# A change to a kernel

A Trainium2 kernel in raw Bass. Each change is traced through the code before it is run; then its result is given, and at the end why.

## The inputs

From the reference program:

~~~python
D_MODEL = 1024
BATCH = 1
SEQ = 512
DEPTH = 1
HEAD_DIM = 64
ROPE_THETA = 10000.0
Q_BLOCK = 128
A_HEADS = 8
A_WIDTH = A_HEADS * HEAD_DIM
A_KV_RANK = 128
A_IDX_HEADS = 4
A_IDX_DIM = 64
A_TOPK_MAX = 256
B_HEADS = 8
B_GROUPS = 2
B_REP = B_HEADS // B_GROUPS
B_WIDTH = B_HEADS * HEAD_DIM
B_KV_WIDTH = B_GROUPS * HEAD_DIM
B_CMP_STRIDE = 16
B_CMP_LEN = 2 * B_CMP_STRIDE
B_CMP_HIDDEN = 256
B_SLC_LEN = 64
B_SLC_TOP = 16
B_WINDOW = 512
D_FF = 2816
MIX_IN_WIDTH = (A_WIDTH + A_KV_RANK + A_IDX_HEADS * A_IDX_DIM + A_IDX_DIM + A_IDX_HEADS
                + B_WIDTH + 6 * B_KV_WIDTH + 3 * B_HEADS + 2 * D_MODEL)
N_MOD = 9
ALPHA = (2.0 * DEPTH) ** 0.25
BETA = (8.0 * DEPTH) ** -0.25
LN_EPS = 1e-5
NEG = -1e30
FORCE_BONUS = 1e4
kernel_name = "hybrid_dsa_nsa_macaron_deepnorm_adaln"
_drawn_inputs = setup_inputs
def setup_inputs(seed: int = 0) -> dict:
    key = jax.random.key(seed)
    ks = jax.random.split(key, 32)
    L = DEPTH
    def w(k, shape, fan_in, scale=1.0):
        return jax.random.normal(k, (L,) + shape, jnp.float32) * (scale * fan_in ** -0.5)
    def gain(k, n):
        return 1.0 + 0.02 * jax.random.normal(k, (L, n), jnp.float32)
    def bias(k, shape):
        return 0.02 * jax.random.normal(k, (L,) + shape, jnp.float32)
    D = D_MODEL
    return {
        "x": jax.random.normal(ks[0], (BATCH, SEQ, D), jnp.float32),
        "c": jax.random.normal(ks[1], (BATCH, D), jnp.float32),
        "w_ada": w(ks[2], (D, N_MOD * D), D),
        "b_ada": bias(ks[3], (N_MOD * D,)),
        "ffn1_w_in": w(ks[4], (D, 2 * D_FF), D),
        "ffn1_w_out": w(ks[5], (D_FF, D), D_FF, BETA),
        "ln1_g": gain(ks[6], D),
        "ln1_b": bias(ks[7], (D,)),
        "w_mix_in": w(ks[8], (D, MIX_IN_WIDTH), D),
        "kv_norm_g": gain(ks[9], A_KV_RANK),
        "w_kv_up": w(ks[10], (A_KV_RANK, 2 * HEAD_DIM), A_KV_RANK),
        "cmp_pe_k": 0.1 * jax.random.normal(ks[11], (L, B_CMP_LEN, HEAD_DIM), jnp.float32),
        "cmp_w1_k": w(ks[12], (B_CMP_LEN * HEAD_DIM, B_CMP_HIDDEN), B_CMP_LEN * HEAD_DIM),
        "cmp_w2_k": w(ks[13], (B_CMP_HIDDEN, HEAD_DIM), B_CMP_HIDDEN),
        "cmp_pe_v": 0.1 * jax.random.normal(ks[14], (L, B_CMP_LEN, HEAD_DIM), jnp.float32),
        "cmp_w1_v": w(ks[15], (B_CMP_LEN * HEAD_DIM, B_CMP_HIDDEN), B_CMP_LEN * HEAD_DIM),
        "cmp_w2_v": w(ks[16], (B_CMP_HIDDEN, HEAD_DIM), B_CMP_HIDDEN),
        "w_br_a": w(ks[17], (A_WIDTH, D), A_WIDTH),
        "w_br_b": w(ks[18], (B_WIDTH, D), B_WIDTH),
        "w_mix_out": w(ks[19], (D, D), D, BETA),
        "ln2_g": gain(ks[20], D),
        "ln2_b": bias(ks[21], (D,)),
        "ffn2_w_in": w(ks[22], (D, 2 * D_FF), D),
        "ffn2_w_out": w(ks[23], (D_FF, D), D_FF, BETA),
        "ln3_g": gain(ks[24], D),
        "ln3_b": bias(ks[25], (D,)),
    }
def setup_inputs(seed=0):
    import zlib
    import numpy as np
    out = dict(_drawn_inputs(seed))
    spreads = {}
    factors = {'b_ada': 4.503,
     'ln1_g': 2.684,
     'ln1_b': 2.769,
     'kv_norm_g': 8.0,
     'cmp_pe_k': 8.0,
     'cmp_w1_k': 3.404,
     'cmp_w2_k': 3.312,
     'cmp_pe_v': 8.0,
     'ln2_g': 7.89,
     'ln2_b': 7.405,
     'ln3_g': 8.082,
     'ln3_b': 8.003}
    for name, (base, spread) in spreads.items():
        noise = np.random.default_rng([zlib.crc32(name.encode()), seed]).standard_normal(out[name].shape)
        drawn = base * np.exp(spread * noise) if base else spread * noise
        out[name] = __import__('jax').numpy.asarray(drawn.astype(out[name].dtype))
    for name, factor in factors.items():
        out[name] = (out[name] * factor).astype(out[name].dtype)
    return out
~~~

## The kernel

This version passes the check below. Parts that the changes do not touch are left out, as marked.

~~~python
from contextlib import ExitStack
import concourse.bass as bass
from concourse import mybir
F32 = mybir.dt.float32
F32R = mybir.dt.float32r
BF16 = mybir.dt.bfloat16
ACT = mybir.ActivationFunctionType
ALU = mybir.AluOpType
AX = mybir.AxisListType.X
P = 128
S = 512
D = 1024
DC = D // P
FF = 2816
FC = FF // P
HD = 64
QB = S // P
NH = 8
HC = NH * HD // P
NI = 4
TOPK = S // 4
ALPHA = 2.0 ** 0.25
EPS = 1e-5
NEG = -1e30
TAKEN = -3e38
NMOD = 9
NADA = NMOD * DC
NC = 31
CW = 32
CL2 = 16
UW = DC * P
OUT_UNITS = 3
FFN_UNITS = 2 * FC + OUT_UNITS * DC
MIX0 = FFN_UNITS
N_ROPE = 12
N_MIX = 18
N_GATE = 2 * DC
G0 = MIX0 + N_MIX
BR0 = G0 + N_GATE
MO0 = BR0 + DC
FFN2 = MO0 + DC
UNITS = FFN2 + FFN_UNITS
RAW = 4
SPLIT = 2
CREDIT = 2
ADA_FIRST = 2 * DC
ADA_LATE = ADA_FIRST + 2 * FC
ADA_RING = 2
TURN_LAG, VALUE_LAG, SUM_LAG, CUT_LAG = 7, 9, 10, 11
PROBS, FACTORS = 8, 8
ADA_WITH = [[ADA_LATE + 2 * c, ADA_LATE + 2 * c + 1] if c < 4 else [ADA_LATE + 4 + c] for c in range(DC)]
V_BADA, V_LN, V_KVG = 0, NADA, NADA + 6 * DC
V_N = V_KVG + 1
C_ID, C_CAUSAL, C_CMP, C_VALID = 0, P, 2 * P, 2 * P + QB * CW
C_N = C_VALID + QB
M_W2K, M_W2V, M_WK, M_WV, M_PEK, M_PEV = 0, 256, 384, 512, 576, 608
M_N = 640
def batch(q):
    return max(1, S // (P * (q + 1)))
def schedule():
    items = []
    for q in range(QB):
        items += [("a", q, h) for h in range(0, NH, batch(q))]
        items.append(("c", q, 0))
        for g in range(2):
            items += [(kind, q, h) for kind in "sw" for h in range(4 * g, 4 * g + 4, batch(q))]
    return items
def decoder_layer(nc, x_t, c_row, w_ada_t, vecs, consts, rope_tab, small_w, cmp_w1, stream, out):
# ... lines 69 to 84 left out
    with ctx:
        def sb(name, shape, dt=F32, stack=ctx):
            return stack.enter_context(nc.sbuf_tensor(name, shape, dt))
        def sem(name):
            return ctx.enter_context(nc.semaphore(name))
        xa = sb("xa", [P, DC, S])
        raw = [sb(f"raw{i}", [P, UW]) for i in range(RAW)]
        w_hi = [sb(f"w_hi{i}", [P, UW], F32R) for i in range(SPLIT)]
        w_lo = [sb(f"w_lo{i}", [P, UW], F32R) for i in range(SPLIT)]
        tmp = [sb(f"tmp{i}", [P, S]) for i in range(8)]
# ... lines 95 to 129 left out
            h_hi = sb("h_hi", [P, FC, S], F32R, use_ffn)
            h_lo = sb("h_lo", [P, FC, S], F32R, use_ffn)
# ... lines 132 to 156 left out
            hid_k = sb("hid_k", [P, 2, 2, CW], F32, early)
            hid_v = sb("hid_v", [P, 2, 2, 4, CW], F32, early)
            cs_tab = sb("cs_tab", [P, 2, S], F32, early)
            acc = [sb(f"acc{q}", [P, P * (q + 1)], F32, early) for q in range(1, QB)]
        k_hi = sb("k_hi", [P, 5, S], F32R)
        k_lo = sb("k_lo", [P, 5, S], F32R)
        q_cut = [sb(f"q_cut{m}", [P, NH, P], F32R) for m in range(2)]
        probs = [tmp[i] for i in (0, 1, 2, 5, 7)] + [sb(f"probs{i}", [P, S]) for i in range(PROBS - 5)]
        bank = [ctx.enter_context(nc.psum_tensor(f"bank{i}", [P, S], F32)) for i in range(8)]
        ident = con[:, C_ID:C_ID + P]
        causal = con[:, C_CAUSAL:C_CAUSAL + P]
        cmp_mask = con[:, C_CMP:C_VALID].rearrange("p (q c) -> p q c", q=QB)
        cos, sin = cs_tab[:, 0, :], cs_tab[:, 1, :]
# ... lines 170 to 177 left out
        hi_ready, lo_ready = sem("hi_ready"), sem("lo_ready")
        units_done = sem("units_done")
        consts_ready = sem("consts_ready")
        c_ready, ada_done = sem("c_ready"), sem("ada_done")
        silu_done, hmul_done, hh_done, h_ready = sem("silu_done"), sem("hmul_done"), sem("hh_done"), sem("h_ready")
# ... lines 183 to 207 left out
        key_pieces = [(0, k_a[:, :], slice(0, P), slice(0, P))]
        for g in range(2):
            for at in (0, HD):
                for n in range(2):
                    rows = slice(g * HD, (g + 1) * HD)
                    key_pieces.append((1 + 2 * n + g, roped[rows, 6 + n, :], rows, slice(at, at + HD)))
        def query_pieces(m, q):
            pieces = []
            for r in range(2):
                rows = slice(r * HD, (r + 1) * HD)
                src = roped[rows, (2, 8)[m]:(2, 8)[m] + 4, q * P:(q + 1) * P]
                heads = slice(r, NH, 2) if m == 0 else slice(r * 4, r * 4 + 4)
                other = slice((1 - r) * HD, (2 - r) * HD)
                pieces.append((src, q_cut[m][rows, heads, :], q_cut[m][other, heads, :]))
            return pieces
        def pair_heads(tile, q, t):
            heads = max(2, batch(q))
            apart = S if batch(q) == 1 else P * (q + 1)
            return tile[:, :heads * apart].rearrange("p (h k) -> p h k", h=heads)[:, :, t * P:(t + 1) * P]
        def branch_gate(kind, q, h, heads):
            at = NH * "csw".index(kind) + h
            return gb[:, q, at:at + heads]
        def y_cut(tile, r):
            q, x = r // 4, r % 2
            return tile[r % 4 // 2][:, 2 * x:2 * x + 2, q * P:(q + 1) * P]
        block = ctx.enter_context(nc.Block())
        @block.sync
        def _(sp):
            def load_unit(slot, u):
                src = stream[bass.ts(u, 1), :, :].rearrange("a p n -> (a p) n")
                sp.dma_start(raw[slot][:, :], src).then_inc(raw_loaded[slot], 16)
            def load_ada(slot, b):
                src = w_ada_t[bass.ts(b, 1), :, :].rearrange("a p n -> (a p) n")
                sp.dma_start(ada[slot][:, :], src).then_inc(ada_loaded[slot], 16)
            def units(first, count, with_ada=False):
                with sp.Fori(0, count // RAW) as it:
                    for k in range(RAW):
                        sp.wait_ge(lo_ready, it * RAW + (first + k - RAW + 1))
                        load_unit((first + k) % RAW, it * RAW + (first + k))
                        if with_ada:
                            sp.wait_ge(ada_done, it * RAW + (ADA_FIRST + k - ADA_RING + 1))
                            load_ada(k % ADA_RING, it * RAW + (ADA_FIRST + k))
            sp.dma_start(c_act[:, :], c_row.partition_broadcast(P)).then_inc(c_loaded, 16)
# ... lines 251 to 288 left out
        def _(pool):
# ... lines 290 to 298 left out
            def centre(p):
                pool.wait_ge(mean_ready, p + 1)
                for k in range(DC):
                    nc.gpsimd.tensor_tensor(xa[:, k, :], xa[:, k, :], tmp[2][:, :], ALU.subtract).then_inc(centred, 1)
# ... lines 303 to 310 left out
            def queries_lo(m, q):
                for r, (src, hi, lo) in enumerate(query_pieces(m, q)):
                    pool.wait_ge(q_hi_done, 4 * q + 2 * m + r + 1)
                    nc.gpsimd.tensor_tensor(lo, src, hi.bitcast(F32), ALU.subtract).then_inc(q_ready, 1)
                    pool.wait_ge(q_ready, 4 * q + 2 * m + r + 1)
# ... lines 316 to 323 left out
            for i, (kind, q, h) in enumerate(items):
# ... lines 325 to 331 left out
                else:
                    nc.gpsimd.tensor_tensor(p, p, fac[:, i % FACTORS, :heads].unsqueeze(2).to_broadcast([P, heads, width]),
                                            ALU.mult).then_inc(scaled, 1)
                if q + 1 < QB and i in (last_a[q], last_b[q]):
                    pool.wait_ge(scaled, i + 1)
# ... lines 337 to 340 left out
        def _(pe):
            def unit(u, slot, groups):
                pe.wait_ge(lo_ready, u + 1)
                at = 0
                for psum, x_hi, x_lo, chunks, first, last in groups:
                    for n, k in enumerate(chunks):
                        w = slice(at * P, (at + 1) * P)
                        one, end = first and n == 0, last and n == len(chunks) - 1
                        nc.tensor.matmul(psum, w_hi[slot][:, w], x_hi[:, k, :], start=one, stop=False)
                        nc.tensor.matmul(psum, w_hi[slot][:, w], x_lo[:, k, :], start=False, stop=False)
                        mm = nc.tensor.matmul(psum, w_lo[slot][:, w], x_hi[:, k, :], start=False, stop=end)
                        at += 1
                mm.then_inc(units_done, 1)
            def first_pair(u, psums, ready, count, x_hi=u_hi, x_lo=u_lo):
                pe.wait_ge(lo_ready, u + 2)
                for k in range(DC):
                    pe.wait_ge(ready, count + k + 1)
                    w = slice(k * P, (k + 1) * P)
                    for i, psum in enumerate(psums):
                        slot = (u + i) % SPLIT
                        nc.tensor.matmul(psum, w_hi[slot][:, w], x_hi[:, k, :], start=k == 0, stop=False)
                        nc.tensor.matmul(psum, w_hi[slot][:, w], x_lo[:, k, :], start=False, stop=False)
                        mm = nc.tensor.matmul(psum, w_lo[slot][:, w], x_hi[:, k, :], start=False, stop=k == DC - 1)
                        if k == DC - 1:
                            mm.then_inc(units_done, 1)
            def ffn(f, u0, phase):
                def hidden(j, u, jj):
                    pe.wait_ge(silu_done, j + 1)
                    unit(u, 0, [(bank[2 * jj][:, :], u_hi, u_lo, range(DC), True, True)])
                    pe.wait_ge(hmul_done, j + 1)
                    unit(u + 1, 1, [(bank[2 * jj + 1][:, :], u_hi, u_lo, range(DC), True, True)])
                pe.wait_ge(silu_done, FC * f + 1)
                pe.wait_ge(hmul_done, FC * f + 1)
                first_pair(u0, (bank[0][:, :], bank[1][:, :]), u_ready, phase * DC)
                hidden(FC * f + 1, u0 + 2, 1)
                with pe.Fori(0, FC // 2 - 1) as it:
                    for jj in range(2):
                        hidden(it * 2 + (FC * f + 2 + jj), it * 4 + (u0 + 4 + 2 * jj), jj)
                def output(it, cc, last=False):
                    pe.wait_ge(z_done, it * 2 + (2 * DC * f + cc + 1))
                    for n in range(OUT_UNITS):
                        ks = range(8 * n, min(8 * n + 8, FC))
                        u = it * (2 * OUT_UNITS) + (u0 + 2 * FC + cc * OUT_UNITS + n)
                        pe.wait_ge(h_ready, FC * f + ks[-1] + 1)
                        if last and n == OUT_UNITS - 1:
                            stats(phase, "sums")
                        unit(u, (cc * OUT_UNITS + n) % SPLIT,
                             [(bank[4 + cc][:, :], h_hi, h_lo, ks, n == 0, n == OUT_UNITS - 1)])
                with pe.Fori(0, DC // 2 - 1) as it:
                    for cc in range(2):
                        output(it, cc)
                for cc in range(2):
                    output(DC // 2 - 1, cc, last=cc == 1)
                stats(phase, "last chunk")
            def stats(p, part):
                for n in range(2):
                    if part == "sums":
                        pe.wait_ge(*((added_done, (DC - 1) * (p + 1)) if n else (sum_ready, p + 1)))
                        of = tmp[4 + n][:, :]
                    elif n == 0:
# ... lines 401 to 422 left out
            def gate_chunk(b, c):
                u = G0 + b
                if c == 0:
                    pe.wait_ge(gate_done, b + 1)
                    pe.wait_ge(lo_ready, u + 1)
                slot, w = u % SPLIT, slice(c * P, (c + 1) * P)
                nc.tensor.matmul(bank[6 + b % 2][:, :], w_hi[slot][:, w], u_hi[:, c, :], start=c == 0, stop=False)
                nc.tensor.matmul(bank[6 + b % 2][:, :], w_hi[slot][:, w], u_lo[:, c, :], start=False, stop=False)
                mm = nc.tensor.matmul(bank[6 + b % 2][:, :], w_lo[slot][:, w], u_hi[:, c, :], start=False, stop=c == DC - 1)
                if c == DC - 1:
                    mm.then_inc(units_done, 1)
            def hidden_layer(t, chunk):
                pe.wait_ge(cmp_in_ready, 4 * (t + 1))
                for hc in range(2):
                    for l in range(CL2):
                        mm = nc.tensor.matmul(bank[t][:, hc * 64:hc * 64 + 2 * NC], w1[:, t, l, hc * P:(hc + 1) * P],
                                              cmp_in[t][:, l, :, :].rearrange("p g i -> p (g i)"),
                                              start=l == 0, stop=l == CL2 - 1)
                        if l % 4 == 3:
                            gate_chunk(chunk // DC, chunk % DC)
                            chunk += 1
                mm.then_inc(hid_done, 1)
# ... lines 445 to 514 left out
            def turns(i):
                kind, q, h = items[i]
                if i >= 2:
                    pe.wait_ge(t_read, i - 1)
                pe.wait_ge(scaled, i + 1)
                for t in range(2 if kind == "c" else batch(q) * (q + 1)):
                    tr = nc.tensor.transpose(bank[3 + i % 2][:, t * P:(t + 1) * P], probs[i % PROBS][:, t * P:(t + 1) * P], ident)
                tr.then_inc(t_done, 1)
# ... lines 523 to 577 left out
        def _(act):
            def copy(to, of, scale=1.0):
                return nc.scalar.activation(to, of, ACT.Copy, scale=scale)
            def hi_at(base, it, per, n):
                u = base + n
                act.wait_ge(raw_loaded[u % RAW], it * (16 * per // RAW) + 16 * (u // RAW + 1))
                act.wait_ge(units_done, it * per + (u + 1))
                copy(w_hi[u % SPLIT][:, :], raw[u % RAW][:, :]).then_inc(hi_ready, 1)
            def unit_hi(u):
                if u < UNITS:
                    act.wait_ge(raw_loaded[u % RAW], 16 * (u // RAW + 1))
                    act.wait_ge(units_done, u + 1)
                    copy(w_hi[u % SPLIT][:, :], raw[u % RAW][:, :]).then_inc(hi_ready, 1)
            def inputs(p, ready):
                def hi(k):
                    act.wait_ge(ub_ready, p * DC + k + 1)
                    copy(u_hi[:, k, :], ub[k % 4][:, :]).then_inc(uh_ready, 1)
                for k in range(DC):
                    act.wait_ge(t_ready, p * DC + k + 1)
                    if k >= 4:
                        act.wait_ge(u_ready, p * DC + k - 3)
                    scale, shift = ready(k)
                    nc.scalar.activation(ub[k % 4][:, :], xa[:, k, :], ACT.Identity, scale=scale, bias=shift)\
                        .then_inc(ub_ready, 1)
                    if k:
                        hi(k - 1)
                    if p == 0 and 3 <= k < 5:
                        unit_hi(k - 3)
                hi(DC - 1)
            def squares(z0, u0, per, residual):
                for c in range(DC):
                    late = per - 1 if c == DC - 1 else per
                    scale, shift = residual(c)
                    nc.scalar.activation(xa[:, c, :], xa[:, c, :], ACT.Identity, scale=scale, bias=shift)\
                        .then_inc(xa_ready, 1)
                    for n in range(late):
                        unit_hi(u0 + c * per + n + 2)
                    act.wait_ge(z_done, CREDIT + z0 + c + 1)
                    if c >= 2:
                        act.wait_ge(added_done, z0 // DC * (DC - 1) + c - 1)
                    nc.scalar.activation(tmp[6 + c % 2][:, :], xa[:, c, :], ACT.Square).then_inc(sq_done, 1)
            def norm(p, next_unit):
                unit_hi(next_unit)
                act.wait_ge(stats_done, 2 * p + 1)
                copy(tmp[2][:, :], bank[6][:, :]).then_inc(mean_ready, 1)
                nc.scalar.activation(tmp[3][:, :], bank[6][:, :], ACT.Square).then_inc(mean2_ready, 1)
                nc.scalar.activation(warm[:, :], warm[:, :], ACT.Sqrt)
                act.wait_ge(var_ready, p + 1)
                nc.scalar.activation(tmp[3][:, :], tmp[3][:, :], ACT.Sqrt).then_inc(std_ready, 1)
            def ffn(f, u0, residual):
                with act.Fori(0, FC // 2) as it:
                    for jj in range(2):
                        j = it * 2 + (FC * f + jj)
                        hi_at(u0, it, 4, 2 * jj + 2)
                        act.wait_ge(units_done, it * 4 + (u0 + 2 * jj + 1 + CREDIT))
                        nc.scalar.activation(tmp[jj][:, :], bank[2 * jj][:, :], ACT.Silu).then_inc(silu_done, 1)
                        hi_at(u0, it, 4, 2 * jj + 3)
                        act.wait_ge(hmul_done, j + (CREDIT + 1))
                        act.wait_ge(consts_ready, 1)
                        copy(h_hi[:, bass.ts(it * 2 + jj, 1), :], tmp[2 + jj][:, :].unsqueeze(1)).then_inc(hh_done, 1)
                squares(2 * DC * f, u0 + 2 * FC, OUT_UNITS, residual)
            act.sem_inc(silu_done, CREDIT)
            act.sem_inc(mix_evac, CREDIT)
            act.sem_inc(gate_done, CREDIT)
            act.wait_ge(c_loaded, 16)
            nc.scalar.activation(c_act[:, :], c_act[:, :], ACT.Silu).then_inc(c_ready, 1)
            inputs(0, lambda k: (aff[:, 0, k:k + 1], mod[:, k:k + 1]))
            ffn(0, 0, lambda c: (ALPHA, 0.0))
            act.wait_ge(consts_ready, 8)
            norm(0, MIX0 + 1)
            inputs(1, lambda k: (aff[:, 0, k:k + 1], aff[:, 1, k:k + 1]))
            def swap(to, of, rows):
                for r in range(0, rows, 64):
                    copy(to[r:r + 32, :], of[r + 32:r + 64, :])
                    last = copy(to[r + 32:r + 64, :], of[r:r + 32, :])
                return last
            act.wait_ge(units_done, CREDIT + MIX0)
            for b in range(2):
                unit_hi(MIX0 + b + 2)
                act.wait_ge(units_done, CREDIT + MIX0 + b + 1)
                if b == 0:
                    copy(small[:, :], bank[0][:, :])
                    swap(tmp[2], bank[0], HD).then_inc(mix_evac, 1)
                else:
                    copy(kvl[:, :], bank[1][:, :])
                    nc.scalar.activation(kvsq[:, :], bank[1][:, :], ACT.Square).then_inc(mix_evac, 1)
            with act.Fori(0, N_ROPE // 4) as it:
                for b in range(4):
                    hi_at(MIX0 + 2, it, 4, b + 2)
                    act.wait_ge(units_done, it * 4 + (MIX0 + 2 + b + 1 + CREDIT))
                    act.wait_ge(consts_ready, 1)
                    act.wait_ge(rope_done, it * 4 + (b + 1))
                    copy(tmp[b % 2][:, :], bank[b % 2][:, :])
                    swap(tmp[2 + b % 2], bank[b % 2], P).then_inc(mix_evac, 1)
            for n, to in ((14, kc), (15, vc), (16, vs_t), (17, vw_t)):
                unit_hi(MIX0 + n + 2)
                act.wait_ge(units_done, CREDIT + MIX0 + n + 1)
                if n == 14:
                    act.wait_ge(rope_done, 13)
                    copy(tmp[0][:, :], bank[0][:, :])
                    swap(tmp[2], bank[0], P).then_inc(mix_evac, 1)
                else:
                    copy(to[:, :], bank[n % 2][:, :]).then_inc(mix_evac, 1)
            act.wait_ge(ms_done, 1)
            nc.scalar.activation(kvsq[:, :], bank[2][:, :], ACT.Sqrt, bias=eps[:, :]).then_inc(kv_std, 1)
            act.wait_ge(small_turned, 1)
            turned = bank[3][:, :].rearrange("p (q f) -> p q f", q=QB)
            copy(wi[:, :, :], turned[:, :, HD:HD + NI], scale=NI ** -0.5).then_inc(small_read, 1)
            nc.scalar.activation(gb[:, :, :], turned[:, :, HD + NI:HD + NI + 3 * NH], ACT.Sigmoid).then_inc(small_read, 1)
            def gate(b):
                act.wait_ge(units_done, G0 + b + 1 + CREDIT)
                nc.scalar.activation(gates[:, b, :], bank[6 + b % 2][:, :], ACT.Sigmoid).then_inc(gate_done, 1)
            act.wait_ge(consts_ready, 10)
            def hidden(t):
                act.wait_ge(hid_done, t + 1)
                for hc in range(2):
                    hid = bank[t][:, hc * 64:hc * 64 + 2 * NC].rearrange("p (g i) -> p g i", g=2)
                    if t == 0:
                        nc.scalar.activation(hid_k[:, hc, :, 0:NC], hid, ACT.Silu).then_inc(hid_ready, 1)
                    else:
                        for g in range(2):
                            for r in range(4):
                                nc.scalar.activation(hid_v[:, hc, g, r, 0:NC], hid[:, g, :], ACT.Silu)\
                                    .then_inc(hid_ready, 1)
# ... lines 702 to 737 left out
            def queries_hi(m, q):
                for src, hi, _ in query_pieces(m, q):
                    copy(hi, src).then_inc(q_hi_done, 1)
            def keys_hi(pieces):
                for j, src, rows, to in pieces:
                    copy(k_hi[to, j, :], src).then_inc(k_hi_done, 1)
# ... lines 744 to 774 left out
            def turned_hi(i):
                if items[i][0] == "c":
                    return
                u, part = pair_of[i]
                q = items[i][1]
                act.wait_ge(t_done, i + 1)
                if u >= 2:
                    act.wait_ge(pv_done, u - 1)
                width = batch(q) * (q + 1) * P
                copy(probs_t_hi[u % 2][:, part * S:part * S + width], bank[3 + i % 2][:, :width]).then_inc(t_hi_done, 1)
# ... lines 785 to 805 left out
            act.wait_ge(y_summed, 4 * QB)
            copy(y_cut(y_hi, 4 * QB - 1), y_sum[:, :2 * P].rearrange("p (c k) -> p c k", c=2)).then_inc(y_hi_done, 1)
            unit_hi(BR0 + 1)
            for c in range(DC):
                unit_hi(BR0 + c + 2)
                act.wait_ge(mf_ready, c + 1)
                copy(m_hi[:, c, :], tmp[c % 2][:, :]).then_inc(mh_done, 1)
            squares(DC, MO0, 1, lambda c: (aff[:, 2, c:c + 1], aff[:, 3, c:c + 1]))
            norm(1, FFN2 + 1)
# ... lines 815 to 822 left out
        def _(dve):
            count, turn = [0], [None]
            def mark(instruction):
                instruction.then_inc(dve_step, 1)
                count[0] += 1
            def hold():
                dve.wait_ge(dve_step, count[0] if turn[0] is None else turn[0][0] * turn[0][1] + count[0])
            def step(instruction):
                mark(instruction)
                hold()
            tt = nc.vector.tensor_tensor
            def lo_at(u0, it, per, n):
                u = u0 + n
                dve.wait_ge(hi_ready, u + 1 if it is None else it * per + (u + 1))
                tt(w_lo[u % SPLIT][:, :], raw[u % RAW][:, :], w_hi[u % SPLIT][:, :].bitcast(F32), ALU.subtract)\
                    .then_inc(lo_ready, 1)
            def unit_lo(u):
                if u < UNITS:
                    lo_at(u, None, 0, 0)
            def ada_block(slot, turn, b):
                dve.wait_ge(ada_loaded[slot], turn)
                ada_product(ada[slot][:, :], b)
            def ada_product(w, b):
                nc.vector.scalar_tensor_tensor(out=w, in0=w, scalar=1.0, in1=c_act[:, :],
                                               op0=ALU.mult, op1=ALU.mult, accum_out=mod[:, bass.ts(b, 1)])\
                    .then_inc(ada_done, 1)
            def add_bias(b0, b1):
                dve.wait_ge(ada_done, b1)
                step(tt(mod[:, b0:b1], mod[:, b0:b1], vec[:, V_BADA + b0:V_BADA + b1], ALU.add))
            def group(m):
                return mod[:, m * DC:(m + 1) * DC]
            def ln(n):
                return vec[:, V_LN + n * DC:V_LN + (n + 1) * DC]
            def prepare(at, g, b, shift, scale):
                step(nc.vector.tensor_scalar(aff[:, at + 1, :], group(scale), 1.0, None, ALU.add))
                step(tt(aff[:, at, :], aff[:, at + 1, :], ln(g), ALU.mult))
                step(tt(aff[:, at + 1, :], aff[:, at + 1, :], ln(b), ALU.mult))
                step(tt(aff[:, at + 1, :], aff[:, at + 1, :], group(shift), ALU.add))
                step(nc.vector.tensor_scalar(aff[:, at + 2, :], ln(g), ALPHA, None, ALU.mult))
                step(nc.vector.tensor_scalar(aff[:, at + 3, :], ln(b), ALPHA, None, ALU.mult))
            def input_lo(p, k):
                dve.wait_ge(uh_ready, p * DC + k + 1)
                tt(u_lo[:, k, :], ub[k % 4][:, :], u_hi[:, k, :].bitcast(F32), ALU.subtract).then_inc(u_ready, 1)
            def inputs(p):
                for k in range(DC):
                    dve.wait_ge(centred, (p - 1) * DC + k + 1)
                    tt(xa[:, k, :], xa[:, k, :], tmp[3][:, :], ALU.mult).then_inc(t_ready, 1)
                    if k >= 2:
                        input_lo(p, k - 2)
                for k in range(DC - 2, DC):
                    input_lo(p, k)
            def outputs(z0, u0, per, gate, sublayer):
                step(nc.vector.memset(tmp[4][:, :], 0.0))
                step(nc.vector.memset(tmp[5][:, :], 0.0))
                for c in range(DC):
                    late = per - 1 if c == DC - 1 else per
                    if sublayer == 0:
                        for b in ADA_WITH[c]:
                            ada_block(b % ADA_RING, 16 * ((b - ADA_FIRST) // ADA_RING + 1), b)
                    for n in range(late):
                        unit_lo(u0 + c * per + n + 2)
                    dve.wait_ge(units_done, CREDIT + u0 + (c + 1) * per)
                    dve.wait_ge(xa_ready, DC * sublayer + c + 1)
                    nc.vector.scalar_tensor_tensor(out=xa[:, c, :], in0=bank[4 + c % 2][:, :], scalar=gate(c),
                                                   in1=xa[:, c, :], op0=ALU.mult, op1=ALU.add).then_inc(z_done, 1)
                    if c == DC - 1:
                        break
                    dve.wait_ge(z_done, CREDIT + z0 + c + 1)
                    add = tt(tmp[4][:, :], tmp[4][:, :], xa[:, c, :], ALU.add)
                    if c == DC - 2:
                        add.then_inc(sum_ready, 1)
                    else:
                        step(add)
                    dve.wait_ge(sq_done, z0 + c + 1)
                    tt(tmp[5][:, :], tmp[5][:, :], tmp[6 + c % 2][:, :], ALU.add).then_inc(added_done, 1)
                    dve.wait_ge(added_done, (DC - 1) * sublayer + c + 1)
            def norm(p, next_unit):
                unit_lo(next_unit)
                dve.wait_ge(mean2_ready, p + 1)
                dve.wait_ge(stats_done, 2 * p + 2)
                step(tt(tmp[3][:, :], bank[7][:, :], tmp[3][:, :], ALU.subtract))
                nc.vector.tensor_scalar(tmp[3][:, :], tmp[3][:, :], 0.0, EPS, ALU.max, ALU.add).then_inc(var_ready, 1)
                dve.wait_ge(std_ready, p + 1)
                step(nc.vector.reciprocal(tmp[3][:, :], tmp[3][:, :]))
            def ffn(f, u0, sublayer):
                with dve.Fori(0, FC // 2) as it:
                    for jj in range(2):
                        j = it * 2 + (FC * f + jj)
                        for n in range(2):
                            lo_at(u0, it, 4, 2 * jj + n + 2)
                            if f == 0:
                                k = 2 * jj + n
                                ada_block(k % ADA_RING, it * (16 * 4 // ADA_RING) + 16 * (k // ADA_RING + 1),
                                          it * 4 + (ADA_FIRST + k))
                        dve.wait_ge(units_done, it * 4 + (u0 + 2 * jj + 2 + CREDIT))
                        dve.wait_ge(silu_done, j + (CREDIT + 1))
                        tt(tmp[2 + jj][:, :], bank[2 * jj + 1][:, :], tmp[jj][:, :], ALU.mult).then_inc(hmul_done, 1)
                        dve.wait_ge(hh_done, j + 1)
                        tt(h_lo[:, bass.ts(it * 2 + jj, 1), :], tmp[2 + jj][:, :].unsqueeze(1),
                           h_hi[:, bass.ts(it * 2 + jj, 1), :].bitcast(F32), ALU.subtract).then_inc(h_ready, 1)
                if f == 0:
                    add_bias(ADA_FIRST, ADA_LATE)
                    step(nc.vector.tensor_scalar(group(2), group(2), 0.5, None, ALU.mult))
                    prepare(0, 0, 1, 3, 4)
                m = 2 if f == 0 else 8
                outputs(2 * DC * f, u0 + 2 * FC, OUT_UNITS, lambda c: mod[:, m * DC + c:m * DC + c + 1], sublayer)
# ... lines 929 to 942 left out
                if k >= 2:
                    input_lo(0, k - 2)
                if 4 <= k < 6:
                    unit_lo(k - 4)
            for k in range(DC - 2, DC):
                input_lo(0, k)
            ffn(0, 0, 0)
            norm(0, MIX0 + 1)
            inputs(1)
            def rotate(to, x, turned, rows, count, part):
                tt(part[:rows, :], x[:rows, :], cos[:rows, :], ALU.mult)
                step(tt(turned[:rows, :], turned[:rows, :], sin[:rows, :], ALU.mult))
                tt(to, part[:rows, :] if count is None else part[:rows, :].unsqueeze(1),
                   turned[:rows, :] if count is None else turned[:rows, :].unsqueeze(1), ALU.add).then_inc(rope_done, 1)
            dve.wait_ge(rope_loaded, 16)
            unit_lo(MIX0 + 2)
            dve.wait_ge(mix_evac, CREDIT + 1)
            rotate(ki2[:HD, :], small, tmp[2], HD, None, tmp[4])
            dve.wait_ge(rope_done, 1)
            nc.vector.tensor_copy(ki2[HD:, :], ki2[:HD, :]).then_inc(rope_done, 1)
            unit_lo(MIX0 + 3)
            with dve.Fori(0, N_ROPE // 4) as it:
                turn[0] = (it, 4)
                for b in range(4):
                    lo_at(MIX0 + 2, it, 4, b + 2)
                    dve.wait_ge(mix_evac, it * 4 + (CREDIT + 2 + b + 1))
                    dve.wait_ge(rope_done, it * 4 + (b + 1))
# ... lines 970 to 993 left out
            nc.vector.scalar_tensor_tensor(out=kvl[:, :], in0=kvl[:, :], scalar=vec[:, V_KVG:V_KVG + 1], in1=kvsq[:, :],
                                           op0=ALU.mult, op1=ALU.mult).then_inc(kvn_ready, 1)
            unit_lo(G0 + 2)
            dve.wait_ge(small_read, 1)
# ... lines 998 to 1014 left out
                def beside(x):
                    hold()
                    if x is None:
                        return nc.vector.memset(pause[:, :], 0.0)
                    u = u0 + x // 2
                    cols = slice(x % 2 * UW // 2, (x % 2 + 1) * UW // 2)
                    if x % 2 == 0:
                        dve.wait_ge(hi_ready, u + 1 if it is None else it * 4 + (u + 1))
                    part = tt(w_lo[u % SPLIT][:, cols], raw[u % RAW][:, cols], w_hi[u % SPLIT][:, cols].bitcast(F32),
                              ALU.subtract)
                    if x % 2:
                        part.then_inc(lo_ready, 1)
# ... lines 1027 to 1091 left out
            def turned_lo(i):
                kind, q, h = items[i]
                ps = bank[3 + i % 2]
                if kind == "c":
                    dve.wait_ge(t_done, i + 1)
                    nc.vector.tensor_copy(cmp_t, ps[:, :2 * P]).then_inc(t_read, 1)
                    return
                u, part = pair_of[i]
                col = slice(part * S, part * S + batch(q) * (q + 1) * P)
                dve.wait_ge(t_hi_done, cut_no[i] + 1)
                tt(probs_t_lo[u % 2][:, col], ps[:, :col.stop - col.start], probs_t_hi[u % 2][:, col].bitcast(F32),
                   ALU.subtract).then_inc(t_read, 1)
            def sum_up(r):
                dve.wait_ge(y_part_ready, r + 1)
                if r:
                    dve.wait_ge(y_ready, r)
                for odd in range(2):
                    rows = slice(odd * HD, (odd + 1) * HD)
                    a, b = [x[:HD, :].rearrange("p (c o k) -> p c o k", c=2, o=2)[:, :, odd, :]
                            for x in (bank[5 + r % 3], y_part)]
                    add = tt(y_sum[rows, :2 * P].rearrange("p (c k) -> p c k", c=2), a, b, ALU.add)
                add.then_inc(y_summed, 1)
            def cut(r):
                dve.wait_ge(y_hi_done, r + 1)
                tt(y_cut(y_lo, r), y_sum[:, :2 * P].rearrange("p (c k) -> p c k", c=2), y_cut(y_hi, r).bitcast(F32),
                   ALU.subtract).then_inc(y_ready, 1)
# ... lines 1118 to 1155 left out
    def unit_blocks(w):
        k, n = w.shape
        return w.reshape(k // P, P, n // P, P).transpose(2, 1, 0, 3).reshape(n // P, P, k)
    def ffn(w_in, w_out):
        a, b = unit_blocks(w_in[:, :FF]), unit_blocks(w_in[:, FF:])
        first = np.stack([a, b], 1).reshape(2 * FC, P, UW)
        o = unit_blocks(w_out)
        o = np.concatenate([o, np.zeros((DC, P, OUT_UNITS * UW - FF), o.dtype)], 2)
        return [first, o.reshape(DC, P, OUT_UNITS, UW).transpose(0, 2, 1, 3).reshape(OUT_UNITS * DC, P, UW)]
# ... lines 1165 to 1176 left out
    def col(v):
        return v.reshape(-1, P).T
# ... lines 1179 to 1182 left out
    def pe(v):
        v = v.reshape(CL2, 2, HD).transpose(2, 1, 0).reshape(HD, 2 * CL2)
        return np.concatenate([v, v], 0)
# ... lines 1186 to 1215 left out
def kernel(**inputs):
    import numpy as np
    import concourse.bacc as bacc
    from concourse.bass_utils import run_bass_kernel_spmd
    arrays = _layout(inputs, np)
    nc = bacc.Bacc("TRN2", target_bir_lowering=False, num_devices=1)
    args = [nc.dram_tensor(k, a.shape, mybir.dt.from_np(a.dtype), kind="ExternalInput").ap()
            for k, a in arrays.items()]
    out = nc.dram_tensor("out", (P, DC, S), F32, kind="ExternalOutput").ap()
    decoder_layer(nc, *args, out)
    got = run_bass_kernel_spmd(nc, [arrays], core_ids=[0]).results[0]["out"]
    return np.ascontiguousarray(got.transpose(1, 0, 2).reshape(D, S).T).reshape(1, S, D)
~~~

## The check

Each version is built for the chip and then run in the instruction-level simulator with its race detector on. The run must end, and the outputs must be finite and agree with the reference within bounds. A version can fail by a data race, a semaphore race, a deadlock, NaN or inf, wrong values, a read of memory that it has not written, or a refusal by the build. The simulator fills memory that was never written with NaN and refuses most reads of bytes that still belong to an earlier tile.

## Change 1, to the kernel above

~~~diff
--- before.py
+++ after.py
@@ -42,6 +42,7 @@
 UNITS = FFN2 + FFN_UNITS
 RAW = 4
 SPLIT = 2
+FIRST_PAIRS = [0, MIX0, MO0, FFN2]
 CREDIT = 2
 ADA_FIRST = 2 * DC
 ADA_LATE = ADA_FIRST + 2 * FC
@@ -160,6 +161,8 @@
             acc = [sb(f"acc{q}", [P, P * (q + 1)], F32, early) for q in range(1, QB)]
         k_hi = sb("k_hi", [P, 5, S], F32R)
         k_lo = sb("k_lo", [P, 5, S], F32R)
+        pair_hi, pair_lo = [[k[:, 2 * i:2 * i + 2, :].rearrange("p a s -> p (a s)") for i in range(SPLIT)]
+                            for k in (k_hi, k_lo)]
         q_cut = [sb(f"q_cut{m}", [P, NH, P], F32R) for m in range(2)]
         probs = [tmp[i] for i in (0, 1, 2, 5, 7)] + [sb(f"probs{i}", [P, S]) for i in range(PROBS - 5)]
         bank = [ctx.enter_context(nc.psum_tensor(f"bank{i}", [P, S], F32)) for i in range(8)]
@@ -211,6 +214,19 @@
                 for n in range(2):
                     rows = slice(g * HD, (g + 1) * HD)
                     key_pieces.append((1 + 2 * n + g, roped[rows, 6 + n, :], rows, slice(at, at + HD)))
+        def parts(u):
+            hi, lo = (pair_hi, pair_lo) if u // 2 * 2 in FIRST_PAIRS else (w_hi, w_lo)
+            return hi[u % SPLIT][:, :], lo[u % SPLIT][:, :]
+        def parts_free(u):
+            first = u // 2 * 2
+            if first in FIRST_PAIRS:
+                n = FIRST_PAIRS.index(first)
+                return FIRST_PAIRS[n - 1] + SPLIT if n else 0
+            return max(0, u - 3 if first - 2 in FIRST_PAIRS else u - 1)
+        def ahead(u0, per, c):
+            if per == 1 and c < 2:
+                return range(u0 + 2, u0 + 4) if c == 0 else range(0)
+            return range(u0 + c * per + 2, u0 + (c + 1) * per + 2 - (c == DC - 1))
         def query_pieces(m, q):
             pieces = []
             for r in range(2):
@@ -357,10 +373,10 @@
                     pe.wait_ge(ready, count + k + 1)
                     w = slice(k * P, (k + 1) * P)
                     for i, psum in enumerate(psums):
-                        slot = (u + i) % SPLIT
-                        nc.tensor.matmul(psum, w_hi[slot][:, w], x_hi[:, k, :], start=k == 0, stop=False)
-                        nc.tensor.matmul(psum, w_hi[slot][:, w], x_lo[:, k, :], start=False, stop=False)
-                        mm = nc.tensor.matmul(psum, w_lo[slot][:, w], x_hi[:, k, :], start=False, stop=k == DC - 1)
+                        hi, lo = parts(u + i)
+                        nc.tensor.matmul(psum, hi[:, w], x_hi[:, k, :], start=k == 0, stop=False)
+                        nc.tensor.matmul(psum, hi[:, w], x_lo[:, k, :], start=False, stop=False)
+                        mm = nc.tensor.matmul(psum, lo[:, w], x_hi[:, k, :], start=False, stop=k == DC - 1)
                         if k == DC - 1:
                             mm.then_inc(units_done, 1)
             def ffn(f, u0, phase):
@@ -586,8 +602,8 @@
             def unit_hi(u):
                 if u < UNITS:
                     act.wait_ge(raw_loaded[u % RAW], 16 * (u // RAW + 1))
-                    act.wait_ge(units_done, u + 1)
-                    copy(w_hi[u % SPLIT][:, :], raw[u % RAW][:, :]).then_inc(hi_ready, 1)
+                    act.wait_ge(units_done, CREDIT + parts_free(u))
+                    copy(parts(u)[0], raw[u % RAW][:, :]).then_inc(hi_ready, 1)
             def inputs(p, ready):
                 def hi(k):
                     act.wait_ge(ub_ready, p * DC + k + 1)
@@ -604,14 +620,15 @@
                     if p == 0 and 3 <= k < 5:
                         unit_hi(k - 3)
                 hi(DC - 1)
+                for n in range(2):
+                    unit_hi((0, MIX0, FFN2)[p] + 2 + n)
             def squares(z0, u0, per, residual):
                 for c in range(DC):
-                    late = per - 1 if c == DC - 1 else per
                     scale, shift = residual(c)
                     nc.scalar.activation(xa[:, c, :], xa[:, c, :], ACT.Identity, scale=scale, bias=shift)\
                         .then_inc(xa_ready, 1)
-                    for n in range(late):
-                        unit_hi(u0 + c * per + n + 2)
+                    for u in ahead(u0, per, c):
+                        unit_hi(u)
                     act.wait_ge(z_done, CREDIT + z0 + c + 1)
                     if c >= 2:
                         act.wait_ge(added_done, z0 // DC * (DC - 1) + c - 1)
@@ -625,16 +642,22 @@
                 act.wait_ge(var_ready, p + 1)
                 nc.scalar.activation(tmp[3][:, :], tmp[3][:, :], ACT.Sqrt).then_inc(std_ready, 1)
             def ffn(f, u0, residual):
-                with act.Fori(0, FC // 2) as it:
+                def hidden(it, jj, first=False):
+                    j = it * 2 + (FC * f + jj)
+                    if not first:
+                        hi_at(u0, it, 4, 2 * jj + 2)
+                    act.wait_ge(units_done, it * 4 + (u0 + 2 * jj + 1 + CREDIT))
+                    nc.scalar.activation(tmp[jj][:, :], bank[2 * jj][:, :], ACT.Silu).then_inc(silu_done, 1)
+                    if not first:
+                        hi_at(u0, it, 4, 2 * jj + 3)
+                    act.wait_ge(hmul_done, j + (CREDIT + 1))
+                    act.wait_ge(consts_ready, 1)
+                    copy(h_hi[:, bass.ts(it * 2 + jj, 1), :], tmp[2 + jj][:, :].unsqueeze(1)).then_inc(hh_done, 1)
+                hidden(0, 0, first=True)
+                hidden(0, 1)
+                with act.Fori(1, FC // 2) as it:
                     for jj in range(2):
-                        j = it * 2 + (FC * f + jj)
-                        hi_at(u0, it, 4, 2 * jj + 2)
-                        act.wait_ge(units_done, it * 4 + (u0 + 2 * jj + 1 + CREDIT))
-                        nc.scalar.activation(tmp[jj][:, :], bank[2 * jj][:, :], ACT.Silu).then_inc(silu_done, 1)
-                        hi_at(u0, it, 4, 2 * jj + 3)
-                        act.wait_ge(hmul_done, j + (CREDIT + 1))
-                        act.wait_ge(consts_ready, 1)
-                        copy(h_hi[:, bass.ts(it * 2 + jj, 1), :], tmp[2 + jj][:, :].unsqueeze(1)).then_inc(hh_done, 1)
+                        hidden(it, jj)
                 squares(2 * DC * f, u0 + 2 * FC, OUT_UNITS, residual)
             act.sem_inc(silu_done, CREDIT)
             act.sem_inc(mix_evac, CREDIT)
@@ -653,7 +676,6 @@
                 return last
             act.wait_ge(units_done, CREDIT + MIX0)
             for b in range(2):
-                unit_hi(MIX0 + b + 2)
                 act.wait_ge(units_done, CREDIT + MIX0 + b + 1)
                 if b == 0:
                     copy(small[:, :], bank[0][:, :])
@@ -838,7 +860,9 @@
                     .then_inc(lo_ready, 1)
             def unit_lo(u):
                 if u < UNITS:
-                    lo_at(u, None, 0, 0)
+                    dve.wait_ge(hi_ready, u + 1)
+                    hi, lo = parts(u)
+                    tt(lo, raw[u % RAW][:, :], hi.bitcast(F32), ALU.subtract).then_inc(lo_ready, 1)
             def ada_block(slot, turn, b):
                 dve.wait_ge(ada_loaded[slot], turn)
                 ada_product(ada[slot][:, :], b)
@@ -871,16 +895,17 @@
                         input_lo(p, k - 2)
                 for k in range(DC - 2, DC):
                     input_lo(p, k)
+                for n in range(2):
+                    unit_lo((MIX0, FFN2)[p - 1] + 2 + n)
             def outputs(z0, u0, per, gate, sublayer):
                 step(nc.vector.memset(tmp[4][:, :], 0.0))
                 step(nc.vector.memset(tmp[5][:, :], 0.0))
                 for c in range(DC):
-                    late = per - 1 if c == DC - 1 else per
                     if sublayer == 0:
                         for b in ADA_WITH[c]:
                             ada_block(b % ADA_RING, 16 * ((b - ADA_FIRST) // ADA_RING + 1), b)
-                    for n in range(late):
-                        unit_lo(u0 + c * per + n + 2)
+                    for u in ahead(u0, per, c):
+                        unit_lo(u)
                     dve.wait_ge(units_done, CREDIT + u0 + (c + 1) * per)
                     dve.wait_ge(xa_ready, DC * sublayer + c + 1)
                     nc.vector.scalar_tensor_tensor(out=xa[:, c, :], in0=bank[4 + c % 2][:, :], scalar=gate(c),
@@ -905,21 +930,26 @@
                 dve.wait_ge(std_ready, p + 1)
                 step(nc.vector.reciprocal(tmp[3][:, :], tmp[3][:, :]))
             def ffn(f, u0, sublayer):
-                with dve.Fori(0, FC // 2) as it:
+                def hidden(it, jj, first=False):
+                    j = it * 2 + (FC * f + jj)
+                    for n in range(2):
+                        if not first:
+                            lo_at(u0, it, 4, 2 * jj + n + 2)
+                        if f == 0:
+                            k = 2 * jj + n
+                            ada_block(k % ADA_RING, it * (16 * 4 // ADA_RING) + 16 * (k // ADA_RING + 1),
+                                      it * 4 + (ADA_FIRST + k))
+                    dve.wait_ge(units_done, it * 4 + (u0 + 2 * jj + 2 + CREDIT))
+                    dve.wait_ge(silu_done, j + (CREDIT + 1))
+                    tt(tmp[2 + jj][:, :], bank[2 * jj + 1][:, :], tmp[jj][:, :], ALU.mult).then_inc(hmul_done, 1)
+                    dve.wait_ge(hh_done, j + 1)
+                    tt(h_lo[:, bass.ts(it * 2 + jj, 1), :], tmp[2 + jj][:, :].unsqueeze(1),
+                       h_hi[:, bass.ts(it * 2 + jj, 1), :].bitcast(F32), ALU.subtract).then_inc(h_ready, 1)
+                hidden(0, 0, first=True)
+                hidden(0, 1)
+                with dve.Fori(1, FC // 2) as it:
                     for jj in range(2):
-                        j = it * 2 + (FC * f + jj)
-                        for n in range(2):
-                            lo_at(u0, it, 4, 2 * jj + n + 2)
-                            if f == 0:
-                                k = 2 * jj + n
-                                ada_block(k % ADA_RING, it * (16 * 4 // ADA_RING) + 16 * (k // ADA_RING + 1),
-                                          it * 4 + (ADA_FIRST + k))
-                        dve.wait_ge(units_done, it * 4 + (u0 + 2 * jj + 2 + CREDIT))
-                        dve.wait_ge(silu_done, j + (CREDIT + 1))
-                        tt(tmp[2 + jj][:, :], bank[2 * jj + 1][:, :], tmp[jj][:, :], ALU.mult).then_inc(hmul_done, 1)
-                        dve.wait_ge(hh_done, j + 1)
-                        tt(h_lo[:, bass.ts(it * 2 + jj, 1), :], tmp[2 + jj][:, :].unsqueeze(1),
-                           h_hi[:, bass.ts(it * 2 + jj, 1), :].bitcast(F32), ALU.subtract).then_inc(h_ready, 1)
+                        hidden(it, jj)
                 if f == 0:
                     add_bias(ADA_FIRST, ADA_LATE)
                     step(nc.vector.tensor_scalar(group(2), group(2), 0.5, None, ALU.mult))
@@ -946,6 +976,8 @@
                     unit_lo(k - 4)
             for k in range(DC - 2, DC):
                 input_lo(0, k)
+            for u in range(2, 4):
+                unit_lo(u)
             ffn(0, 0, 0)
             norm(0, MIX0 + 1)
             inputs(1)
@@ -955,12 +987,10 @@
                 tt(to, part[:rows, :] if count is None else part[:rows, :].unsqueeze(1),
                    turned[:rows, :] if count is None else turned[:rows, :].unsqueeze(1), ALU.add).then_inc(rope_done, 1)
             dve.wait_ge(rope_loaded, 16)
-            unit_lo(MIX0 + 2)
             dve.wait_ge(mix_evac, CREDIT + 1)
             rotate(ki2[:HD, :], small, tmp[2], HD, None, tmp[4])
             dve.wait_ge(rope_done, 1)
             nc.vector.tensor_copy(ki2[HD:, :], ki2[:HD, :]).then_inc(rope_done, 1)
-            unit_lo(MIX0 + 3)
             with dve.Fori(0, N_ROPE // 4) as it:
                 turn[0] = (it, 4)
                 for b in range(4):
~~~

### Trace

1. The diff, in order:
 - The constant `FIRST_PAIRS = [0, MIX0, MO0, FFN2]`.
 - `pair_hi`/`pair_lo`: views of `k_hi`/`k_lo` planes 0..3, two planes per slot.
 - Helpers `parts`, `parts_free`, `ahead`.
 - PE `first_pair` reads `parts(u + i)`.
 - ACT `unit_hi` writes `parts(u)[0]` and waits `units_done >= CREDIT + parts_free(u)`. `inputs` adds two units, `squares` uses `ahead`, `ffn` peels its first trip, and the MIX0+2/+3 units leave the `b` loop.
 - DVE: the same for `unit_lo`, `inputs`, `outputs` and `ffn`, plus units 2 and 3 before `ffn(0, 0, 0)`. `unit_lo(MIX0 + 2)` and `unit_lo(MIX0 + 3)` are removed.

2. Numbers: FC=22, FFN_UNITS=44+24=68, MIX0=68, G0=86, BR0=102, MO0=110, FFN2=118, UNITS=186. All four firsts are even, so `u // 2 * 2` picks exactly 0/1, 68/69, 110/111 and 118/119. A pair view has 2·512=1024 columns, which equals UW. The planes are contiguous, so the rearrange is dense. F32R in SBUF is the dtype that `w_hi` had, so the operands stay legal for ACT, DVE and PE.

3. Is a w slot reused too soon after a pair? `parts_free(2)=max(0,-1)=0`, and the slot is fresh. Unit 70: 67, so the wait is 69, meaning units 0..66 are done. The last w user of slot 0 is 66. Unit 71: 68, with last user 67. Unit 112: 109, with last user 108. Unit 72 goes through `hi_at(MIX0+2, 0, 4, 2-2...)`; in that loop u=MIX0+2+b+2 starts at 72 with wait u+1=73, so 70 is done. These counts hold.

4. Are all units cut once, in order? FFN1: 0 and 1 in `inputs`, 2 and 3 at its end; `hidden(0,1)` does 4 and 5; trips 1..10 do 6..45. `ahead(44,3,0)`=46..48, and c=7 gives range(67,69)=67,68. `norm` takes 69. `inputs(1)` takes 70 and 71. Output stage at MO0: c=0 gives 112,113; c=1 none; c=2 gives 114; c=7 gives range(119,119), empty; c=6 gives 118; `norm` takes 119. `inputs(2)` takes 120 and 121. DVE matches. No unit is missed or doubled.

5. Can the earlier cut of 2 and 3 deadlock? DVE now needs `hi_ready` 4 before `ada_block` 16. SP's `units(..., with_ada)` interleaves raw loads with `ada_done` waits. With `first`=4 the units 0..3 are loaded ahead. With `first`=2, unit 3 follows only a wait of `ada_done >= 15`. The first runs. `first`=0 would ask for waits of `lo_ready >= -3`, an unlikely call. The call itself is among the left-out lines.
 At c=0 of the MO0 stage, unit 113 needs `lo_ready >= 110` for its raw slot, which is met, and units 110/111 do not wait for it.

6. Who else owns the bytes of `k_hi`/`k_lo`? Before the change they served only `keys_hi`, its low part and the scores. `h_hi` and `h_lo` are created at a deeper indentation on the stack `use_ffn`; `hid_k`, `hid_v`, `cs_tab` and `acc` likewise on `early`. `k_hi = sb(...)` stands one level out, after both blocks. A tensor is given back when its context exits, so a later allocation can take the same space. Is that certain to happen here?
 Sizes per partition in KiB: xa 16, raw 16, w_hi+w_lo 16, tmp 16, u_hi+u_lo 32 (the shape follows from `u_hi[:, k, :]` for eight k), c_act 4 and ada 8 (width UW). Sum 108. h_hi+h_lo are 2·22·2=88, giving 196 with con (388·4 bytes) and vec on top. The Trainium skill's SBUF page puts the usable space at about 208. k_hi+k_lo are another 20, and q_cut is 8. That is over 216, so `k_*` cannot all lie apart from the FFN-only tensors: it shares bytes with h, or with ada/c_act if those are also scoped.

7. Where in that region? After k_hi come k_lo (10), q_cut (8), three extra probs (6). Take 98 for the lasting part, ending at X. Then k_hi begins no later than about X+110-34=X+76. An FFN region of 88 to 100 from X covers at least k_hi and most of k_lo. The region before k_hi holds mix tensors such as `roped` and `gates` (16·2=32), so the start is probably in h_lo rather than at X. The exact offset is not printed.

8. Are h and the pairs live together? Pair 0/1: PE reads it in `first_pair`, and `h_hi` chunk 0 is written only after `hmul_done`, which follows both units. That is safe against h. Pair 118/119: written during the MO0 stage and consumed before FFN2's first `h_hi` write. Also safe against h.
 Pair 68/69: `squares` at c=7 issues `unit_hi(67)` and then `unit_hi(68)`, before `act.wait_ge(z_done, CREDIT + z0 + c + 1)`. Unit 67 waits `units_done >= 68`, so units 0..65 are done. Unit 68's own wait is `CREDIT + parts_free(68)` = 2+2 = 4. Its raw data needs `lo_ready >= 65`, long met.

9. So ACT may write pair_hi[0] while PE runs output units 66 and 67. These read `h_hi`/`h_lo` chunks 8..15 and 16..21 (`ks = range(8 * n, min(8 * n + 8, FC))`). DVE writes pair_lo[0] through `unit_lo(68)` before its own `units_done >= CREDIT + 68` wait, with the same exposure. Before the change, unit 68 went into w slot 0 after unit 66 (wait 69), and never into these bytes. Wherever the two pair-slot-0 ranges fall on h chunks 8..21, nothing orders the write with the read. Only chunks 0..7 of each tensor are dead by then. Unit 69 in `norm` comes after the z_done wait, so it closes.

10. Second owner: `early`. `cs_tab` and its neighbours leave their stack right before `k_hi` is allocated, so k_hi/k_lo start on their bytes. `cs_tab` is filled by DMA before `dve.wait_ge(rope_loaded, 16)`, close to the time when PE reads pair 68/69. The DMA's waits were written when k_hi was unused there, and the SP hunk is unchanged. Whether those particular bytes meet depends on the left-out part of `early`. This adds to the risk but does not settle it.

11. Pair 110/111 against keys: `unit_hi(110)` is issued at c=6 of the BR0 loop, after `act.wait_ge(y_summed, 4 * QB)`. The last probability-value products, and thus all score matmuls issued earlier on PE, are finished; the Trainium skill's TensorE page says matmuls complete in program order. `unit_lo` follows `hi_ready`. Keys overwrite pair 68/69 only after roped data, past units 68/69. Both close.

12. Weighing: the counts and slots are consistent, and a deadlock is improbable. The weak place is the new lifetime of `k_hi`/`k_lo` inside FFN1's tail and the start of the mix, guarded only by `units_done >= 4`. The space sum says these bytes are shared. The forecast is an unordered overlap between the unit 68 cuts and PE's reads of h, or with a load into an `early` tensor. What remains open is the offset, which could fall on dead chunks.

Verdict before the run: it fails with a data race (chance of passing: 39 in 100).

### Result

The version failed with a data race.

~~~text
RaceCondition: Single-core race (core 0)
WRITE(k_hi) without proper synchronization with prior op READ(h_lo) which is PE instruction #1550, but this WRITE is only synchronized with PE instructions through #1542.
Prior Instruction I-1115 :  PE Matmult out=[dt.float32@bank5_set:[[512, 128], [1, 512]]] in=[dt.float32r@h_lo_set+5120:[[11264, 128], [1, 512]], dt.float32r@w_hi0_set+256:[[1024, 128], [1, 128]]] start_tensor_calc=False stop_tensor_calc=False tile_size=(128, 128) tile_position=(0, 0) 
Current Instruction I-3742 : ACT Activation wait:S[units_done]>=4 out=[dt.float32r@k_hi_set:[[2560, 128], [1, 1024]]] in=[dt.float32@raw0_set:[[1024, 128], [1, 1024]], 0, 1, 0] func=ActivationFunctionType.Copy  update:S[hi_ready]++1
~~~

## Trying a fix

Steps 8 and 9 found it. The ACT write of `k_hi` with `units_done` >= 4 is `unit_hi(68)`. PE #1550 reads `h_lo` chunk 10 (5120/512) from `w_hi0` into bank5, which fits unit 66; #1542 fits unit 65's end. Both pair cuts need units 66 and 67 finished.

~~~diff
--- before.py
+++ after.py
@@ -221,4 +221,6 @@
             first = u // 2 * 2
             if first in FIRST_PAIRS:
+                if first == MIX0:
+                    return MIX0
                 n = FIRST_PAIRS.index(first)
                 return FIRST_PAIRS[n - 1] + SPLIT if n else 0
~~~

Units 68 and 69 now wait for `units_done` >= 70, so every FFN1 read of `h_hi` and `h_lo` is over; DVE follows through `hi_ready`. No cycle appears: unit 67 is cut before unit 68 on both engines, and the sums for `stats` are made at c=6. The larger risk is a hidden second fault: a DMA into an `early` tensor, in left-out SP lines, may meet the live pair on the same bytes. That keeps the odds near even. Chance of passing: 50 in 100.

The patched version passed the check.

The run confirms the order through `units_done` >= 70; the patched version was not run on a chip. It cures the fault and gives up the overlap of unit 68's cuts with the tail of FFN1. "Both pair cuts need units 66 and 67 finished" goes beyond the message, which shows only a unit 66 read, and unit 69 already came after `z_done`. The feared DMA clash, a guess at left-out lines, did not show.

## Why change 1 failed

A write over shared bytes must be ordered after the last read of those bytes through the earlier tensor. The rule comes from the message and the code. Before the change, the waits for the mix projections protected these bytes: by the printed lines `k_hi` was written only by `keys_hi`, from the mix projections' results; the calls are left out.

A chip would be harmed too (not run): the Trainium skill's overview calls unsynced access to the same memory by independent engines a real hazard, and FFN1 could multiply by weight data.

The trace in hindsight. The forecast was right, and steps 8 and 9 decided it.

Step 12 is false in "guarded only by `units_done >= 4`": `unit_hi(67)` on the same queue had already waited for 68, as step 9 itself used. Step 7's numbers do not show "covers at least k_hi and most of k_lo": from X+76, a region of 88 reaches only 2 of `k_lo`'s 10 KiB.

Step 3 misquotes the call for unit 72: its last argument is `b + 2`, which is 2 at b=0, and not `2-2`; the unit and the wait of 73 are right.

Step 7's offset was an estimate; the result settles that `k_hi` meets `h_lo`. Step 10's order of stack exits and step 5's `units` calls rested on left-out lines. The patched version keeps pair 68/69 in `k_hi` and passed, so step 10's clash did not show in the check. Step 9's exposure of `unit_lo(68)` is likely; the new wait closes it through `hi_ready`.

To carry over. When a write is moved earlier, or into a buffer that may share bytes with a released tensor, check its wait against the last use of the shared bytes through that tensor, as well as against the buffer's own previous use.
